# A change to a kernel

A Trainium2 kernel in Tile. Each change is traced through the code before it is run; then its result is given, and at the end why.

## The inputs

From the reference program:

~~~python
D_MODEL = 1024
BATCH = 1
SEQ = 512
DEPTH = 2
GRID_W = 64
CTX_LEN = 256
D_FF = 2752
N_MOD = 9
EPS = 1e-6
D_FOURIER = D_MODEL // 2
FOURIER_CH = 128
FOURIER_GROUPS = D_FOURIER // FOURIER_CH
D_SGU = D_MODEL // 2
SGU_CH = 128
SGU_GROUPS = D_SGU // SGU_CH
CHUNK = 128
HEAD_DIM = 128
N_HEADS = D_MODEL // HEAD_DIM
N_KV_HEADS = 2
GROUP = N_HEADS // N_KV_HEADS
ROPE_AXIS_DIM = HEAD_DIM // 2
ROPE_THETA = 10000.0
Q_BLOCK = 128
kernel_name = "hybrid_fnet_gmlp_gqa_dit_prefix"
_drawn_inputs = setup_inputs
def setup_inputs(seed: int = 0) -> dict:
    key = jax.random.key(seed)
    ks = jax.random.split(key, 24)
    n_even = (DEPTH + 1) // 2
    n_odd = DEPTH // 2
    def nrm(k, shape, fan_in, s=1.0):
        return s * jax.random.normal(k, shape, jnp.float32) * (fan_in ** -0.5)
    def gain(k, shape):
        return 1.0 + 0.05 * jax.random.normal(k, shape, jnp.float32)
    return {
        "x": jax.random.normal(ks[0], (BATCH, SEQ, D_MODEL), jnp.float32),
        "c": jax.random.normal(ks[1], (BATCH, D_MODEL), jnp.float32),
        "ctx": jax.random.normal(ks[2], (BATCH, CTX_LEN, D_MODEL), jnp.float32),
        "c_ctx": jax.random.normal(ks[3], (D_MODEL,), jnp.float32),
        "w_mod": nrm(ks[4], (DEPTH, D_MODEL, N_MOD * D_MODEL), D_MODEL, 0.5),
        "b_mod": 0.02 * jax.random.normal(ks[5], (DEPTH, N_MOD * D_MODEL), jnp.float32),
        "g_ffn1": gain(ks[6], (DEPTH, D_MODEL)),
        "w_ffn1_gu": nrm(ks[7], (DEPTH, D_MODEL, 2 * D_FF), D_MODEL),
        "w_ffn1_down": nrm(ks[8], (DEPTH, D_FF, D_MODEL), D_FF),
        "g_mix": gain(ks[9], (DEPTH, D_MODEL)),
        "g_ffn2": gain(ks[10], (DEPTH, D_MODEL)),
        "w_ffn2_gu": nrm(ks[11], (DEPTH, D_MODEL, 2 * D_FF), D_MODEL),
        "w_ffn2_down": nrm(ks[12], (DEPTH, D_FF, D_MODEL), D_FF),
        "g_final": gain(ks[13], (D_MODEL,)),
        "w_in_ab": nrm(ks[14], (n_even, D_MODEL, D_FOURIER + 2 * D_SGU), D_MODEL),
        "g_v": gain(ks[15], (n_even, SGU_GROUPS, SGU_CH)),
        "w_s": nrm(ks[16], (n_even, SGU_GROUPS, CHUNK, CHUNK), CHUNK, 0.5),
        "b_s": 1.0 + 0.02 * jax.random.normal(ks[17], (n_even, SGU_GROUPS, CHUNK), jnp.float32),
        "w_out_ab": nrm(ks[18], (n_even, D_FOURIER + D_SGU, D_MODEL), D_FOURIER + D_SGU),
        "w_qkv": nrm(ks[19], (n_odd, D_MODEL, (N_HEADS + 2 * N_KV_HEADS) * HEAD_DIM), D_MODEL),
        "g_q": gain(ks[20], (n_odd, HEAD_DIM)),
        "g_k": gain(ks[21], (n_odd, HEAD_DIM)),
        "w_o": nrm(ks[22], (n_odd, N_HEADS * HEAD_DIM, D_MODEL), N_HEADS * HEAD_DIM),
    }
def setup_inputs(seed=0):
    import zlib
    import numpy as np
    out = dict(_drawn_inputs(seed))
    spreads = {}
    factors = {'ctx': 5.036,
     'g_ffn1': 5.199,
     'g_mix': 4.412,
     'g_ffn2': 5.621,
     'g_v': 8.0,
     'b_s': 8.0,
     'g_q': 8.0,
     'g_k': 8.0}
    for name, (base, spread) in spreads.items():
        noise = np.random.default_rng([zlib.crc32(name.encode()), seed]).standard_normal(out[name].shape)
        drawn = base * np.exp(spread * noise) if base else spread * noise
        out[name] = __import__('jax').numpy.asarray(drawn.astype(out[name].dtype))
    for name, factor in factors.items():
        out[name] = (out[name] * factor).astype(out[name].dtype)
    return out
~~~

## The kernel

This version passes the check below. Parts that the changes do not touch are left out, as marked.

~~~python
from contextlib import ExitStack, contextmanager
import concourse.bass as bass
import concourse.tile as tile
from concourse import mybir
from concourse._compat import with_exitstack
F32 = mybir.dt.float32
F32R = mybir.dt.float32r
AF = mybir.ActivationFunctionType
ALU = mybir.AluOpType
AX = mybir.AxisListType
P = 128
D = 1024
NK = D // P
SEQ = 512
CTX = 256
TOK = SEQ + CTX
DEPTH = 2
D_FF = 2752
NF = 22
HALF = 64
N_MOD = 9
EPS = 1e-6
HEADS = 8
ATT_SCALE = P ** -0.5
FSYM = 258
CHUNKS = [(0, 6), (6, 12), (12, 18), (18, 22)]
X = (0, SEQ)
LATER = 300
HOOK = 2
HK = (-1, -1, 1, 2, 3, 4, 2, 6)
ADDL = 3
STEPS = (8, 3, 2)
EARLY = 60
NSLOT = 36
UNIT = 1032
SLOT = 774
XA = (0, SEQ // 2)
XB = (SEQ // 2, SEQ // 2)
C = (SEQ, CTX)
@with_exitstack
def net(ctx: ExitStack, tc: tile.TileContext, a: dict, upto: int = 99):
    nc = tc.nc
    PSUM = bass.MemoryType.PSUM
    const = ctx.enter_context(tc.tile_pool(name="const", bufs=1))
    acts = ctx.enter_context(tc.tile_pool(name="acts", bufs=NSLOT))
    wraw = ctx.enter_context(tc.tile_pool(name="wraw", bufs=3))
    wsplit = ctx.enter_context(tc.tile_pool(name="wsplit", bufs=8))
    wsum = ctx.enter_context(tc.tile_pool(name="wsum", bufs=2))
    mraw = ctx.enter_context(tc.tile_pool(name="mraw", bufs=2))
    gdram = ctx.enter_context(tc.tile_pool(name="gdram", bufs=1, space=bass.MemoryType.DRAM))
    work = ctx.enter_context(tc.tile_pool(name="work", bufs=2))
    psum = {}
    @contextmanager
    def psum_pools(**kinds):
        with ExitStack() as es:
            for tag, (n, bufs) in kinds.items():
                psum[tag] = (es.enter_context(tc.tile_pool(name="ps" + tag, bufs=bufs, space=PSUM)), n)
            yield
    def ps_tile(tag):
        pool, n = psum[tag]
        return pool.tile([P, n * 512], F32, name="ps" + tag, tag=tag)
    std = dict(T=(3, 2), B=(1, 2))
    def banks():
        return ps_tile("T")
    def bank():
        return ps_tile("B")
    def slot(dt=F32, nm="S"):
        return acts.tile([P, SLOT], dt, name=nm, tag="S")[:, :TOK]
    def load_const(nm):
        t = const.tile(list(a[nm].shape), F32, name=nm)
        nc.sync.dma_start(out=t, in_=a[nm])
        return t
    sc = load_const("cvec")
    ident = load_const("ident")
    xs = [const.tile([P, TOK], F32, name=f"x{d}") for d in range(NK)]
    ones = const.tile([P, P], F32, name="ones")
    nc.vector.memset(ones, 1.0 / D)
    eps = const.tile([P, 1], F32, name="eps")
    nc.vector.memset(eps, EPS)
    nc.scalar.activation(sc, sc, AF.Silu)
    mods = [[const.tile([P, N_MOD * NK], F32, name=f"mod{l}{v}") for v in range(2)] for l in range(DEPTH)]
    def f32(t):
        return t.bitcast(F32)
    def split(hi, lo, src):
        nc.scalar.copy(hi, src)
        nc.vector.tensor_tensor(out=lo, in0=src, in1=f32(hi), op=ALU.subtract)
    def load_unit(srcs, n):
        raw = wraw.tile([P, UNIT], F32, name="raw", tag="raw")
        hi = wsplit.tile([P, UNIT], F32R, name="whi", tag="w")
        lo = wsplit.tile([P, UNIT], F32R, name="wlo", tag="w")
        rv, hv, lv = (t[:, :1024].rearrange("p (k n) -> p k n", n=n) for t in (raw, hi, lo))
        at = 0
        for src in srcs:
            kn = src.shape[1]
            nc.sync.dma_start(out=rv[:, at:at + kn], in_=src)
            at += kn
        split(hv[:, :at], lv[:, :at], rv[:, :at])
        return hv, lv
    def load_last(srcs, apart):
        kn = srcs[0].shape[1]
        raw = wraw.tile([P, UNIT], F32, name="raw", tag="raw")
        if apart:
            outs = [(slot(F32R, "dhi")[:, :kn * P], slot(F32R, "dlo")[:, :kn * P]) for _ in srcs]
        else:
            unit = [wsplit.tile([P, UNIT], F32R, name="w" + z, tag="w") for z in ("hi", "lo")]
            outs = [[t[:, z * kn * P:(z + 1) * kn * P] for t in unit] for z in range(2)]
        views = []
        for z, (src, out) in enumerate(zip(srcs, outs)):
            rv, hv, lv = (t.rearrange("p (k n) -> p k n", n=P) for t in (raw[:, z * kn * P:(z + 1) * kn * P], *out))
            nc.sync.dma_start(out=rv, in_=src)
            nc.scalar.copy(hv[:, :kn - 1], rv[:, :kn - 1])
            nc.scalar.copy(hv[0:HALF, kn - 1], rv[0:HALF, kn - 1])
            nc.gpsimd.memset(f32(hv[HALF:P, kn - 1]), 0.0)
            nc.scalar.copy(lv[:, kn - 1], rv[:, kn - 1])
            nc.vector.tensor_tensor(out=lv[:, :kn - 1], in0=rv[:, :kn - 1], in1=f32(hv[:, :kn - 1]), op=ALU.subtract)
            nc.vector.tensor_tensor(out=lv[HALF:P, kn - 1], in0=rv[HALF:P, kn - 1], in1=f32(lv[HALF:P, kn - 1]), op=ALU.subtract)
            views.append((hv, lv))
        return views
    def mm3(out, st, mv, first, last, lead=0):
        order = ((1, 0), (0, 0), (0, 1)) if lead == 0 else ((0, 1), (0, 0), (1, 0))
        for j, (x, y) in enumerate(order):
            nc.tensor.matmul(out=out, lhsT=st[x], rhs=mv[y], start=first and j == 0, stop=last and j == 2)
    def mod_load(l, cb, half):
        raws = []
        for k0 in range(0, NK, 3):
            n = min(3, NK - k0)
            t = slot(F32, "mraw0")[:, :n * 256].rearrange("p (k c) -> p k c", c=256)
            nc.sync.dma_start(out=t, in_=a["wmod"][l, cb][:, k0:k0 + n, half * 256:half * 256 + 256])
            raws += [t[:, k] for k in range(n)]
        return raws
    def mod_rows(raws):
        ps = bank()
        for j, r in enumerate(raws):
            for k in range(NK):
                nc.tensor.matmul(out=ps[0:2, j * 256:j * 256 + 256], lhsT=sc[:, k], rhs=r[k], start=k == 0, stop=k == NK - 1)
        row = work.tile([P, 512], F32, name="mrow", tag="sq")
        nc.scalar.copy(row[0:2], ps[0:2])
        return row
    def mod_cols(l, cbs, half, row):
        pt = bank()
        for t in range(4):
            nc.tensor.transpose(pt[:, 2 * t:2 * t + 2], row[0:2, t * P:(t + 1) * P], ident[0:2, 0:2])
        pv = pt[:, 0:8].rearrange("p (j t v) -> p j t v", t=2, v=2)
        for j, cb in enumerate(cbs):
            c = slice(cb * 4 + half * 2, cb * 4 + half * 2 + 2)
            for v in range(2):
                nc.vector.tensor_tensor(out=mods[l][v][:, c], in0=pv[:, j, :, v], in1=bmod[:, l, c], op=ALU.add)
    def mod_tile(l, j, vecs):
        raw = mraw.tile([P, UNIT], F32, name="mraw", tag="mraw")[:, :D]
        nc.sync.dma_start(out=raw, in_=a["wmodT"][l, j])
        for v in vecs:
            junk = work.tile([P, D], mybir.dt.bfloat16, name="sq", tag="sq")
            nc.vector.tensor_tensor_reduce(out=junk, in0=raw, in1=sb[:, v], scale=1.0, scalar=bmod[:, l, j:j + 1], op0=ALU.mult, op1=ALU.add,
                                           accum_out=mods[l][v][:, j:j + 1])
    class Background:
        def __init__(self):
            self.todo = []
        def add(self, l, cbs, vecs):
            for cb in cbs:
                self.todo += [(l, cb * 4 + t, vecs) for t in range(4)]
        def step(self, n=1):
            with tc.high_priority(offset=-LATER):
                while n and self.todo:
                    mod_tile(*self.todo.pop(0))
                    n -= 1
        def drain(self):
            self.step(10 ** 6)
    bg = Background()
    scales = {}
    def norm_scale(l, v, gi, m, upto=NK):
        if (l, v, gi) not in scales:
            scales[l, v, gi] = [const.tile([P, NK], F32, name=f"gs{l}{v}{gi}"), 0]
        t, have = scales[l, v, gi]
        if have < upto:
            nc.vector.scalar_tensor_tensor(out=t[:, have:upto], in0=mods[l][v][:, m * 8 + have:m * 8 + upto], scalar=1.0, in1=gn[:, gi, have:upto],
                                           op0=ALU.add, op1=ALU.mult)
            scales[l, v, gi][1] = upto
        return t
    def half_gate(l, v, m):
        t = const.tile([P, NK], F32, name=f"hg{l}{v}{m}")
        nc.vector.tensor_scalar(out=t, in0=mods[l][v][:, m * 8:m * 8 + 8], scalar1=0.5, scalar2=None, op0=ALU.mult)
        return t
    def rstd_newton(out, ms, r0, u):
        nc.scalar.activation(r0, ms, AF.Abs_reciprocal_sqrt, bias=eps)
        newton(out, ms, r0, u)
    def newton(out, ms, r0, u):
        nc.vector.scalar_tensor_tensor(out=u, in0=r0, scalar=-0.5, in1=r0, op0=ALU.mult, op1=ALU.mult)
        nc.vector.scalar_tensor_tensor(out=u, in0=ms, scalar=EPS, in1=u, op0=ALU.add, op1=ALU.mult)
        nc.vector.scalar_tensor_tensor(out=out, in0=u, scalar=1.5, in1=r0, op0=ALU.add, op1=ALU.mult)
    def early_table(src, func=AF.Abs_reciprocal_sqrt):
        t = work.tile([P, 1], F32, name="tab", tag="tab", bufs=1)
        nc.scalar.activation(t, src[:, 0:1], func, bias=eps)
    class Norm:
        def __init__(self, cols):
            self.c0, self.w = cols
            self.sum = work.tile([P, 512 if self.c0 == 0 else 256], F32, name="ssum", tag="ssumA" if self.c0 == 0 else "ssumB", bufs=1)
            self.n = 0
            self.more = []
            self.r = self.ms = None
        def add(self, d, apart=False):
            src = xs[d][:, self.c0:self.c0 + self.w]
            if self.n == 0:
                nc.scalar.activation(self.sum[:, :self.w], src, AF.Square)
            else:
                sq = work.tile([P, 512], F32, name="sq", tag="sq")
                nc.scalar.activation(sq[:, :self.w], src, AF.Square)
                if apart:
                    self.more.append(sq)
                else:
                    nc.vector.tensor_tensor(out=self.sum[:, :self.w], in0=self.sum[:, :self.w], in1=sq[:, :self.w], op=ALU.add)
            self.n += 1
        def mean(self):
            w = self.w
            self.ms = bank()[:, :w]
            parts = [self.sum, *self.more]
            for i, t in enumerate(parts):
                nc.tensor.matmul(out=self.ms, lhsT=ones, rhs=t[:, :w], start=i == 0, stop=i == len(parts) - 1)
            self.r0 = work.tile([P, 512], F32, name="sq", tag="sq")[:, :w]
            nc.scalar.activation(self.r0, self.ms, AF.Abs_reciprocal_sqrt, bias=eps)
        def root(self):
            w = self.w
            r = work.tile([P, 512 if self.c0 == 0 else 256], F32, name="rstd", tag="rstdA" if self.c0 == 0 else "rstdB", bufs=1)
            newton(r[:, :w], self.ms, self.r0, self.sum[:, :w])
            self.r = r
        def rstd(self):
            self.mean()
            self.root()
    def normalise(norm, h, gs, shift, d0=0, d1=NK):
        c0, w = norm.c0, norm.w
        t = {}
        for s in range(d0, d1 + 3):
            if s < d1:
                t[s] = slot(F32, "t")[:, :w]
                nc.vector.tensor_tensor(out=t[s], in0=xs[s][:, c0:c0 + w], in1=norm.r[:, :w], op=ALU.mult)
            d = s - 1
            if d0 <= d < d1:
                nc.scalar.activation(t[d], t[d], AF.Identity, scale=gs[:, d:d + 1], bias=shift[:, d:d + 1])
            d = s - 2
            if d0 <= d < d1:
                if d not in h:
                    h[d] = (slot(F32R, "hhi"), slot(F32R, "hlo"))
                nc.scalar.copy(h[d][0][:, c0:c0 + w], t[d])
            d = s - 3
            if d0 <= d < d1:
                hi, lo = cut(h[d], c0, w)
                nc.vector.tensor_tensor(out=lo, in0=t[d], in1=f32(hi), op=ALU.subtract)
    def cut(pair, c0, w):
        return (pair[0][:, c0:c0 + w], pair[1][:, c0:c0 + w])
    def load_gu(i, f):
        if f == NF - 1:
            return [load_unit([a["wgut"][i]], P)]
        return [load_unit([a["wgu"][i, f, o]], P) for o in range(2)]
    def forms(i, f):
        raws = []
        for o in range(2):
            raw = wraw.tile([P, UNIT], F32, name="raw", tag="raw")
            nc.sync.dma_start(out=raw[:, :1024].rearrange("p (k n) -> p k n", n=P), in_=a["wgu"][i, f, o])
            raws += [raw[:, :512], raw[:, 512:1024]]
        a11, a12, a21, a22 = raws
        sa, sb_ = (wsum.tile([P, UNIT], F32, name="s", tag="s") for _ in range(2))
        s1, s2, s3, s4 = sa[:, :512], sa[:, 512:1024], sb_[:, :512], sb_[:, 512:1024]
        w = []
        def part(src):
            t = wsplit.tile([P, UNIT], F32R, name="wf", tag="w")
            split(t[:, :512], t[:, 512:1024], src)
            w.append((t[:, :512], t[:, 512:1024]))
        part(a11)
        nc.vector.tensor_tensor(out=s1, in0=a21, in1=a22, op=ALU.add)
        part(s1)
        nc.vector.tensor_tensor(out=s2, in0=s1, in1=a11, op=ALU.subtract)
        part(s2)
        part(a12)
        nc.vector.tensor_tensor(out=s3, in0=a11, in1=a21, op=ALU.subtract)
        part(s3)
        nc.vector.tensor_tensor(out=s4, in0=a12, in1=s2, op=ALU.subtract)
        part(s4)
        part(a22)
        return w
    def moving(h, hw):
        out = []
        for k in range(NK // 2):
            t = []
            for z in (k, k + NK // 2):
                t.append(slot(F32, "t"))
                nc.vector.tensor_tensor(out=t[-1][:, :2 * hw], in0=f32(h[z][0][:, :2 * hw]), in1=f32(h[z][1][:, :2 * hw]), op=ALU.add)
            (b11, b12), (b21, b22) = ((x[:, :hw], x[:, hw:2 * hw]) for x in t)
            u, v = slot(F32, "t"), slot(F32, "t")
            t1, t3, t2, t4 = u[:, :hw], u[:, hw:2 * hw], v[:, :hw], v[:, hw:2 * hw]
            nc.vector.tensor_tensor(out=t1, in0=b12, in1=b11, op=ALU.subtract)
            nc.vector.tensor_tensor(out=t3, in0=b22, in1=b12, op=ALU.subtract)
            nc.vector.tensor_tensor(out=t2, in0=b22, in1=t1, op=ALU.subtract)
            nc.vector.tensor_tensor(out=t4, in0=b21, in1=t2, op=ALU.subtract)
            pairs = []
            for x in (u, v):
                pairs.append((slot(F32R, "thi"), slot(F32R, "tlo")))
                split(*(z[:, :2 * hw] for z in pairs[-1]), x[:, :2 * hw])
            one, two = (lambda p: cut(p, 0, hw)), (lambda p: cut(p, hw, hw))
            out.append([one(h[k]), one(pairs[0]), one(pairs[1]), one(h[k + NK // 2]), two(pairs[0]), two(h[k + NK // 2]), two(pairs[1])])
        return out
    def seven(w, b, ps, gf, hw, fresh):
        pa, pm, pe = (ps[:, z * 512:z * 512 + hw] for z in range(3))
        t = slot(F32, "pu")
        p5, u2 = t[:, :hw], t[:, hw:2 * hw]
        def product(j, out, first):
            for k in range(NK // 2):
                st = [z[:, k * P:(k + 1) * P] for z in w[j]]
                for n, (x, y) in enumerate(((1, 0), (0, 0), (0, 1))):
                    nc.tensor.matmul(out=out, lhsT=st[x], rhs=b[k][j][y], start=first and k == n == 0, stop=k == 3 and n == 2, skip_group_check=True)
        if fresh:
            nc.tensor.matmul(out=pm, lhsT=w[0][0][:, :P], rhs=b[0][0][0], start=True, stop=True, skip_group_check=True)
        product(0, pa, True)
        product(1, pe, True)
        nc.scalar.copy(pm, pa)
        product(2, pm, False)
        nc.scalar.copy(p5, pe)
        product(3, pa, False)
        nc.scalar.copy(u2, pm)
        product(4, pm, False)
        nc.scalar.activation(gf[:, :hw], pa, AF.Silu)
        product(5, pe, False)
        nc.vector.tensor_tensor(out=p5, in0=pm, in1=p5, op=ALU.add)
        product(6, pm, False)
        nc.vector.tensor_tensor(out=gf[:, hw:2 * hw], in0=pe, in1=u2, op=ALU.add)
        nc.scalar.activation(gf[:, hw:2 * hw], gf[:, hw:2 * hw], AF.Silu)
        nc.vector.tensor_tensor(out=gf[:, :hw], in0=pm, in1=gf[:, :hw], op=ALU.mult)
        nc.vector.tensor_tensor(out=gf[:, hw:2 * hw], in0=p5, in1=gf[:, hw:2 * hw], op=ALU.mult)
    def ffn(l, which, h, groups, bg_steps, first=None, last=None, after=None, pre={}, hooks={}):
        i = l * 2 + which
        first, last = first or groups, last or groups
        wd = groups[-1][0] + groups[-1][1]
        gd = {}
        def keep_g(f, gf):
            rows = P if f < NF - 1 else HALF
            gd[f] = gdram.tile([P, TOK], F32, name=f"g{f}", tag=f"g{f}")
            nc.sync.dma_start(out=gd[f][:rows, :wd], in_=gf[:rows, :wd])
        def plain(fs, gs):
            ws, gfs, pss = {}, {}, {}
            for f in fs:
                if f in pre:
                    ws[f] = pre[f]
                else:
                    with tc.high_priority(offset=EARLY if len(fs) == 2 else 0):
                        ws[f] = load_gu(i, f)
                gfs[f], pss[f] = slot(F32, "gf"), banks()
            def place(f, c0, n):
                ps = pss[f]
                return (ps[:, c0:c0 + n], ps[:, 512 + c0:512 + c0 + n]) if c0 < SEQ else (ps[:, 1024:1024 + n], ps[:, 1280:1280 + n])
            def mac(f, o, k, c0, n):
                w = ws[f][o]
                mm3(place(f, c0, n)[o], (w[0][:, k], w[1][:, k]), cut(h[k], c0, n), k == 0, k == NK - 1)
            for c0, n in gs:
                if len(fs) == 2 and c0 < SEQ:
                    for part in [fs] if c0 == 0 else [(f,) for f in fs]:
                        for k in range(NK):
                            if c0 == 0 and k in hooks:
                                hooks[k]()
                            for f in part:
                                for o in range(2):
                                    mac(f, o, k, c0, n)
                else:
                    for f in fs:
                        for o in reversed(range(len(ws[f]))):
                            for k in range(NK):
                                mac(f, o, k, c0, n)
            for f in fs:
                for c0, n in gs:
                    gp, up = place(f, c0, n)
                    if f == NF - 1:
                        gp, up = gp[HALF:P], gp[0:HALF]
                    gv = gfs[f][:gp.shape[0], c0:c0 + n]
                    nc.scalar.activation(gv, gp, AF.Silu)
                    nc.vector.tensor_tensor(out=gv, in0=up, in1=gv, op=ALU.mult)
                keep_g(f, gfs[f])
                bg.step(bg_steps)
        plain((0, 1), first)
        b = moving(h, wd // 2)
        two = [banks(), banks()]
        for f in range(2, NF - 1):
            w = forms(i, f)
            gf = slot(F32, "gf")
            seven(w, b, two[f % 2], gf, wd // 2, f < 4)
            keep_g(f, gf)
            bg.step(bg_steps)
        plain((NF - 1,), groups)
        hg = {v: half_gate(l, v, which * 6 + 2) for v in {int(c0 >= SEQ) for c0, _ in groups}}
        for f0, f1 in CHUNKS:
            gt = {}
            for f in range(f0, f1):
                rows = P if f < NF - 1 else HALF
                gf = slot(F32, "gr")
# ... lines 391 to 397 left out
            def down(w, c0, n, o, fs):
                for f in range(f0, f1)[fs]:
                    st, mv = (w[0][:, f - f0], w[1][:, f - f0]), cut(gt[f], c0, n)
                    if f < NF - 1:
                        mm3(o, st, mv, f == f0, f == f1 - 1)
                    else:
                        for z in (1, 0):
                            nc.tensor.matmul(out=o, lhsT=st[z], rhs=mv[z], start=False, stop=z == 0)
            if f1 < NF:
                for dp in range(4):
                    w = [load_unit([a["wdn"][i, dp * 2 + dd, :, f0:f1]], P) for dd in range(2)]
                    project(dp, w, groups, down, hg)
                    bg.step(bg_steps)
            else:
                us = [load_last([a["wdn"][i, dp * 2 + dd, :, f0:f1] for dd in range(2)], dp >= 2) for dp in range(4)]
                for gi, g in enumerate(last):
                    for dp in range(4):
                        project(dp, us[dp], [g], down, hg)
                        after.passed(gi, dp, (1 - gi) * 4 + 3 - dp)
    def project(dp, w, groups, body, gates):
        ps = banks()
        outs = []
        for c0, n in groups:
            at, pitch = (c0, 512) if c0 < SEQ else (1024, 256)
            o = [ps[:, at + dd * pitch:at + dd * pitch + n] for dd in range(2)]
            for terms in (slice(0, -1), slice(-1, None)) if c0 < SEQ else (slice(None),):
                for dd in (1, 0):
                    body(w[dd], c0, n, o[dd], terms)
            outs += [(dp * 2 + dd, c0, n, o[dd]) for dd in (1, 0)]
        for d, c0, n, o in outs:
            xv = xs[d][:, c0:c0 + n]
            nc.vector.scalar_tensor_tensor(out=xv, in0=o, scalar=gates[int(c0 >= SEQ)][:, d:d + 1], in1=xv, op0=ALU.mult, op1=ALU.add)
    def out_proj(wname, feats, groups, gates, after):
        def body(w, c0, n, o, ks):
            for k in range(NK)[ks]:
                mm3(o, (w[0][:, k], w[1][:, k]), cut(feats[k], c0, n), k == 0, k == NK - 1)
        ws = {}
        order = ((0, 0), (0, 1), (1, 0), (1, 1), (2, 0), (3, 0), (2, 1), (3, 1))
        for j, (dp, gi) in enumerate(order):
            if gi == 0:
                ws[dp] = [load_unit([a[wname][dp * 2 + dd]], P) for dd in range(2)]
            project(dp, ws[dp], [groups[gi]], body, gates)
            after.passed(gi, dp, 7 - j)
    def load_nat(src):
        u = [load_unit([src[:, 4 * z:4 * z + 4]], 256) for z in (1, 0)][::-1]
        return [(u[k // 4][0][:, k % 4], u[k // 4][1][:, k % 4]) for k in range(NK)]
    def proj_nat(jobs, h, tiles, hooks={}, beside=()):
        pss = [banks() for _ in jobs]
        nb = tiles // 2
        at = lambda j, t: pss[j][:, (t % nb) * 512 + (t // nb) * 256:(t % nb) * 512 + (t // nb) * 256 + 256]
        outer = nb if len(jobs) > 1 else 0
        order = [(j, t, k) for k in range(NK) for j in range(len(jobs)) for t in range(outer)]
        order += [(j, t, k) for j in range(len(jobs)) for t in range(outer, tiles) for k in range(NK)]
        for i, (j, t, k) in enumerate(order):
            if (j, t) == (0, 0) and k in hooks:
                hooks[k]()
            if beside and i % (len(order) // len(beside)) == 4:
                beside[i // (len(order) // len(beside))]()
            mm3(at(j, t), cut(h[k], t * P, P), jobs[j][0][k], k == 0, k == NK - 1, 1)
        for j, (_, evac) in enumerate(jobs):
            v = pss[j][:, :nb * 512].rearrange("p (t z g c) -> p g z t c", z=2, g=2, c=P)
            for g in range(2):
                evac(v[:, g], g)
    def like_ps(t, tiles):
        return t[:, :tiles * P].rearrange("p (z t c) -> p z t c", z=2, c=P)
    def keep(dt=F32):
        return mraw.tile([P, UNIT], dt, name="keep", tag="mraw")
    def row_const(t, nm):
        nc.sync.dma_start(out=t, in_=a[nm].partition_broadcast(P))
        return t
    def small(nm, n):
        return work.tile([P, n], F32, name=nm, tag=nm, bufs=1)
    def mean_sq(out, src, tiles):
        junk = (slot(F32, "junk") if tiles > 4 else work.tile([P, 512], F32, name="sq", tag="sq"))[:, :tiles * P]
        nc.scalar.activation(junk, src, AF.Square, scale=P ** -0.5)
        nc.vector.tensor_reduce(out=out, in_=junk.rearrange("p (t c) -> p t c", c=P), op=ALU.add, axis=AX.X)
    def table(nm, n, pool, tag, size, at=None, **kw):
        t = pool.tile([P, size], F32R, name=nm, tag=tag, **kw)
        src = a[nm] if at is None else a[nm][at]
        nc.gpsimd.dma_start(out=t[:, :n], in_=src)
        return t
    def mixer0(h, hooks):
        gv = row_const(slot(F32, "gv")[:, :512], "gv")
        ws = wsum.tile([P, UNIT], F32R, name="ws", tag="s")
        wst = slot(F32, "wst")[:, :512]
        nc.sync.dma_start(out=wst.rearrange("p (h q) -> p h q", q=P), in_=a["wsT"])
        split(ws[:, :512], ws[:, 512:1024], wst)
        wshi, wslo = (ws[:, i * 512:i * 512 + 512].rearrange("p (h q) -> p h q", q=P) for i in range(2))
        feats = [None] * NK
        ut, vt, rss, at = {}, {}, {}, {}
        def u_proj(pr, beside=()):
            def evac(ps, g):
                ut[pr * 2 + g] = slot(F32, "u")
                nc.scalar.activation(like_ps(ut[pr * 2 + g], 6), ps, AF.Gelu_apprx_tanh)
            proj_nat([(load_nat(a["wab"][2 + pr]), evac)], h, 6, beside=beside)
        def v_job(pr):
            def evac(ps, g):
                vt[pr * 2 + g] = slot(F32, "v")
                nc.scalar.activation(like_ps(vt[pr * 2 + g], 6), ps, AF.Gelu_apprx_tanh)
            with tc.high_priority(offset=EARLY):
                return load_nat(a["wab"][4 + pr]), evac
        def a_proj(pr, beside=()):
            def evac(ps, g):
                at[pr * 2 + g] = (slot(F32R, "ahi"), slot(F32R, "alo"))
                split(*(like_ps(z, 6) for z in at[pr * 2 + g]), ps)
            proj_nat([(load_nat(a["wab"][pr]), evac)], h, 6, beside=beside)
        def sgu_in(hd):
            v = vt[hd]
            for t in range(6):
                p = v[:, t * P:(t + 1) * P]
                nc.vector.scalar_tensor_tensor(out=p, in0=p, scalar=rss[:, hd * 6 + t:hd * 6 + t + 1], in1=gv[:, hd * P:(hd + 1) * P],
                                               op0=ALU.mult, op1=ALU.mult)
            vt[hd] = (slot(F32R, "vhi"), slot(F32R, "vlo"))
            split(*vt[hd], v)
        def sgu(hd):
            pss = [bank()[:, :384] for _ in range(2)]
            half = lambda t, z: t[:, z * 384:z * 384 + 384]
            for z in range(2):
                mm3(pss[z], (wshi[:, hd], wslo[:, hd]), [half(t, z) for t in vt[hd]], True, True, 1)
            for z in range(2):
                u = half(ut[hd], z)
                nc.vector.scalar_tensor_tensor(out=u, in0=pss[z], scalar=bs[:, hd:hd + 1], in1=u, op0=ALU.add, op1=ALU.mult)
        def sgu_out(hd):
            feats[4 + hd] = (slot(F32R, "fhi"), slot(F32R, "flo"))
            pss = [bank() for _ in range(2)]
            for t in range(6):
                nc.tensor.transpose(pss[t // 3][:, t % 3 * P:(t % 3 + 1) * P], ut[hd][:, t * P:(t + 1) * P], ident)
            for z in range(2):
                split(*cut(feats[4 + hd], z * 384, 384), pss[z][:, :384])
        proj_nat([v_job(0), v_job(1)], h, 6, hooks)
        ss = small("vss", 24)
        for hd in range(4):
            mean_sq(ss[:, hd * 6:hd * 6 + 6], vt[hd], 6)
        rss = small("vrs", 24)
        rstd_newton(rss, ss, small("vr0", 24), small("vu0", 24))
        u_proj(0)
        for hd in range(4):
            sgu_in(hd)
        part = lambda f, hd: lambda: f(hd)
        u_proj(1, [part(sgu, 0), part(sgu, 1)])
        tx = [[table("tx_hi", 1032, mraw, "mraw", UNIT, at=z) for z in range(2)]]
        cc = table("ccs", 512, acts, "S", SLOT)
        a_proj(0, [part(sgu_out, 0), part(sgu, 2), part(sgu_out, 1), part(sgu, 3)])
        tx.append([table("tx_lo", 1032, wsplit, "w", UNIT, at=z) for z in range(2)])
        tcx = table("tc", 1032, wsplit, "w", UNIT)
        a_proj(1)
        css = [[cc[:, 256 * z + s * P:256 * z + s * P + P] for z in range(2)] for s in range(2)]
# ... lines 545 to 547 left out
        def dft_tokens(g):
# ... lines 549 to 554 left out
            hi, lo = (acts.tile([P, SLOT], F32R, name="cs", tag="S")[:, :3 * FSYM] for _ in range(2))
# ... lines 556 to 558 left out
        def dft_channels(g):
# ... lines 560 to 565 left out
            q = work.tile([P, 512], F32, name="fq", tag="sq")
# ... lines 567 to 583 left out
    def attention(h, hooks):
        misc = const.tile([P, 384], F32, name="amisc")
        gq, gk = row_const(misc[:, :P], "gq"), row_const(misc[:, P:2 * P], "gk")
        qss, qscale, u1, u2 = (misc[:, 256 + 32 * z:288 + 32 * z] for z in range(4))
# ... lines 588 to 601 left out
        def rope_apply(src, z):
            c_, s_ = rope[z + "cos"], rope[z + "sin"]
            tmp = work.tile([P, 512], F32, name="rt", tag="sq")
# ... lines 605 to 612 left out
        def evac_k(ps, g):
            kn[g] = slot(F32, "kn")
            nc.scalar.copy(like_ps(kn[g], 6), ps)
        def evac_v(ps, g):
            vn[g] = (slot(F32R, "vhi"), slot(F32R, "vlo"))
            split(*(like_ps(z, 6) for z in vn[g]), ps)
        with tc.high_priority(offset=EARLY):
# ... lines 620 to 635 left out
        def turn_k(g):
            kT[g] = (slot(F32R, "kThi"), slot(F32R, "kTlo"))
            pss = [bank() for _ in range(2)]
            for t in range(6):
                nc.tensor.transpose(pss[t // 3][:, t % 3 * P:(t % 3 + 1) * P], kn[g][:, t * P:(t + 1) * P], ident)
            for z in range(2):
                split(*cut(kT[g], z * 384, 384), pss[z][:, :384])
# ... lines 643 to 645 left out
            def evac(ps, g):
                qt = slot(F32, "qn")[:, :512]
                qns[qp * 2 + g] = qt
                nc.scalar.copy(like_ps(qt, 4), ps)
# ... lines 650 to 655 left out
        def post_q(hd):
            qr = qns[hd]
            rope_apply(qr, "q")
            for t in range(4):
                qt = qr[:, t * P:(t + 1) * P]
                nc.scalar.activation(qt, qt, AF.Copy, scale=qscale[:, hd * 4 + t:hd * 4 + t + 1])
        feats, qs, soft, parts = {}, {}, {}, {}
        def turn_q(hd):
            qs[hd] = (slot(F32R, "qhi"), slot(F32R, "qlo"))
            ps = bank()
            for t in range(4):
                nc.tensor.transpose(ps[:, t * P:(t + 1) * P], qns[hd][:, t * P:(t + 1) * P], ident)
            split(*cut(qs[hd], *X), ps)
        def scores(hd, half):
            st = work.tile([P, 8], F32, name="st", tag="st", bufs=3)
# ... lines 671 to 687 left out
        def turn_p(hd, half):
            pts = soft.pop((hd, half))
            parts[hd, half] = []
            for kp in range(3):
                if kp != 1:
                    unit = [wsplit.tile([P, UNIT], F32R, name="p" + z, tag="w") for z in ("hi", "lo")]
# ... lines 694 to 701 left out
        def values(hd, half):
            if half == 0:
                feats[hd] = (slot(F32R, "ohi"), slot(F32R, "olo"))
            po = bank()
            for k, p in enumerate(parts.pop((hd, half))):
                mm3(po[:, :256], cut(vn[hd // 4], k * P, P), p, k == 0, k == 5)
            split(*cut(feats[hd], half * 256, 256), po[:, :256])
        part = lambda f, *z: lambda: f(*z)
# ... lines 710 to 720 left out
        pools.enter_context(psum_pools(A=(2, 2), B=(1, 4)))
# ... lines 722 to 737 left out
        return [feats[hd] for hd in range(HEADS)]
    def sh(l, v, m):
        return mods[l][v][:, m * 8:m * 8 + 8]
    class Stage:
        def __init__(self, l, gi, m, groups, func=AF.Silu):
            self.l, self.gi, self.m, self.func = l, gi, m, func
            self.norms = [Norm(g) for g in groups]
            self.h = {}
            self.hooks = {HOOK: self.late}
            self.made = 0
        def passed(self, gi, dp, left):
            x, c = self.norms
            if (gi, dp) == (0, 0):
                for n in self.norms:
                    norm_scale(self.l, int(n.c0 >= SEQ), self.gi, self.m + 1)
            if gi == 0 or left > ADDL:
                for d in (dp * 2 + 1, dp * 2):
                    self.norms[gi].add(d)
            if (gi, dp) == (0, 1):
                early_table(x.sum)
            if left <= 3 and x.n == NK and x.ms is None:
                x.mean()
            elif x.ms is not None and x.r is None:
                x.root()
            if left <= 2 and x.r is not None and self.made < STEPS[left]:
                self.make(x, self.made, STEPS[left])
                self.made = STEPS[left]
        def late(self):
            c = self.norms[1]
            for d in range(c.n, NK):
                c.add(d)
            c.rstd()
            if self.func:
                early_table(c.r0, self.func)
            self.make(c)
        def make(self, n, d0=0, d1=NK):
            v = int(n.c0 >= SEQ)
            normalise(n, self.h, norm_scale(self.l, v, self.gi, self.m + 1, d1), sh(self.l, v, self.m), d0, d1)
    both = [X, C]
    pools = ctx.enter_context(ExitStack())
    pools.enter_context(psum_pools(**std))
    raws = {}
    def mods_load(half, blocks):
        for cb in blocks:
            raws[cb, half] = mod_load(0, cb, half)
    rows = {}
    def mods_rows(half, blocks):
        rows[blocks, half] = mod_rows([raws[cb, half] for cb in blocks])
    def mods_make(half, blocks, d0):
        mod_cols(0, blocks, half, rows[blocks, half])
        st.make(st.norms[0], d0, d0 + 2)
    st = Stage(0, 0, 0, both)
# ... lines 790 to 795 left out
    pre = {0: load_gu(0, 0), 1: load_gu(0, 1)}
# ... lines 797 to 802 left out
    sb = const.tile([P, 2, D], F32, name="sb")
# ... lines 804 to 808 left out
    hooks = {}
    for k, f in ((HK[0], lambda: mods_rows(1, (0, 2))), (HK[1], lambda: mods_make(1, (0, 2), 2)), (HK[2], lambda: mods_rows(0, (1, 3))),
                 (HK[3], lambda: mods_make(0, (1, 3), 4)), (HK[4], lambda: mods_rows(1, (1, 3))), (HK[5], lambda: mods_make(1, (1, 3), 6)), (HK[6], lambda: [st.norms[1].add(d) for d in range(NK)]), (HK[7], st.late)):
        hooks.setdefault(k, []).append(f)
    for f in hooks.pop(-1, []):
        f()
    hooks = {k: lambda fs=fs: [f() for f in fs] for k, fs in hooks.items()}
    bg.add(0, range(4, 18), (0, 1))
    nxt = Stage(0, 2, 3, both, AF.Gelu_apprx_tanh)
    ffn(0, 0, st.h, both, 2, pre=pre, after=nxt, hooks=hooks)
    bg.drain()
    if upto >= 1:
        st = nxt
        feats = mixer0(st.h, st.hooks)
        nxt = Stage(0, 4, 6, both)
        out_proj("wout", feats, both, [sh(0, 0, 5), sh(0, 1, 5)], nxt)
    if upto >= 2:
        st = nxt
        bg.add(1, range(0, 10), (0, 1))
        bg.add(1, range(10, 18), (0,))
        nxt = Stage(1, 1, 0, both)
        ffn(0, 1, st.h, both, 2, after=nxt, hooks=st.hooks)
        bg.drain()
    if upto >= 3:
        st = nxt
        nxt = Stage(1, 3, 3, both, None)
        ffn(1, 0, st.h, both, 0, after=nxt, hooks=st.hooks)
    if upto >= 4:
        st = nxt
        feats = attention(st.h, st.hooks)
        nxt = Stage(1, 5, 6, [XA, XB])
        out_proj("wo", feats, [XA, XB], [sh(1, 0, 5)], nxt)
    if upto >= 5:
        st = nxt
        class Final:
            def __init__(self):
                self.norms = [Norm(XA), Norm(XB)]
                self.t = [[], []]
            def passed(self, gi, dp, left):
                n = self.norms[gi]
                t = slot(F32, "ot")[:, :2 * n.w].rearrange("p (d c) -> p d c", d=2)
                for d in (dp * 2 + 1, dp * 2):
                    n.add(d, left == 0)
                for d in (dp * 2 + 1, dp * 2):
                    nc.scalar.activation(t[:, d % 2], xs[d][:, n.c0:n.c0 + n.w], AF.Copy, scale=gn[:, 6, d:d + 1])
                self.t[gi].append(t)
                if (gi, dp) == (0, 1):
                    early_table(n.sum)
                if left == 3:
                    self.norms[0].mean()
                elif left == 2:
                    self.norms[0].root()
                elif left == 0:
                    n.rstd()
                    for gi in range(2):
                        self.out(gi)
            def out(self, gi):
                n = self.norms[gi]
                for dp, t in enumerate(self.t[gi]):
                    nc.vector.tensor_tensor(out=t, in0=t, in1=n.r[:, None, :n.w].to_broadcast([P, 2, n.w]), op=ALU.mult)
                    nc.sync.dma_start(out=a["outT"][2 * dp * P:(2 * dp + 2) * P, n.c0:n.c0 + n.w].rearrange("(d p) c -> p d c", p=P), in_=t)
        ffn(1, 1, st.h, [X], 0, first=[XA, XB], last=[XA, XB], after=Final(), hooks=st.hooks)
    if upto < 6:
        for d in range(NK):
            nc.sync.dma_start(out=a["outT"][d * P:(d + 1) * P], in_=xs[d][:, :512])
def tables():
    import numpy as np
    def parts(t):
        t = np.asarray(t, np.float64)
        bits = t.astype(np.float32).view(np.uint32).astype(np.uint64)
        bits = ((bits + 0x7FF + ((bits >> 12) & 1)) >> 12) << 12
        hi = bits.astype(np.uint32).view(np.float32)
        return hi, (t - hi).astype(np.float32)
# ... lines 882 to 899 left out
    sgn = np.tile(np.repeat([-1.0, 1.0], 32), 2)
# ... lines 901 to 923 left out
    tiles = lambda w, n: w.reshape(NK, P, -1, n).transpose(2, 1, 0, 3)
# ... lines 925 to 936 left out
def kernel(**inputs):
# ... lines 938 to 942 left out
    aps = {n: nc.dram_tensor(n, v.shape, mybir.dt.from_np(v.dtype), kind="ExternalInput").ap() for n, v in arrays.items()}
    aps["outT"] = nc.dram_tensor("outT", (D, SEQ), F32, kind="ExternalOutput").ap()
# ... lines 945 to 949 left out
~~~

## The check

Each version is built for the chip and then run in the instruction-level simulator with its race detector on. The run must end, and the outputs must be finite and agree with the reference within bounds. A version can fail by a data race, a semaphore race, a deadlock, NaN or inf, wrong values, a read of memory that it has not written, or a refusal by the build. The simulator fills memory that was never written with NaN and refuses most reads of bytes that still belong to an earlier tile. Tile gives a tile its slot at its first write; tiles of one tag take their slots in the order in which the code first writes them, while other ready work may be reordered; a deadlock over slots is found when the kernel is built.

## Change 1, to the kernel above

~~~diff
--- before.py
+++ after.py
@@ -31,7 +31,7 @@
 ADDL = 3
 STEPS = (8, 3, 2)
 EARLY = 60
-NSLOT = 36
+NSLOT = 37
 UNIT = 1032
 SLOT = 774
 XA = (0, SEQ // 2)
@@ -44,8 +44,7 @@
     const = ctx.enter_context(tc.tile_pool(name="const", bufs=1))
     acts = ctx.enter_context(tc.tile_pool(name="acts", bufs=NSLOT))
     wraw = ctx.enter_context(tc.tile_pool(name="wraw", bufs=3))
-    wsplit = ctx.enter_context(tc.tile_pool(name="wsplit", bufs=8))
-    wsum = ctx.enter_context(tc.tile_pool(name="wsum", bufs=2))
+    wsplit = ctx.enter_context(tc.tile_pool(name="wsplit", bufs=10))
     mraw = ctx.enter_context(tc.tile_pool(name="mraw", bufs=2))
     gdram = ctx.enter_context(tc.tile_pool(name="gdram", bufs=1, space=bass.MemoryType.DRAM))
     work = ctx.enter_context(tc.tile_pool(name="work", bufs=2))
@@ -225,12 +224,17 @@
         def rstd(self):
             self.mean()
             self.root()
-    def normalise(norm, h, gs, shift, d0=0, d1=NK):
+    def normalise(norm, h, gs, shift, d0=0, d1=NK, ts=None):
         c0, w = norm.c0, norm.w
         t = {}
         for s in range(d0, d1 + 3):
             if s < d1:
-                t[s] = slot(F32, "t")[:, :w]
+                if ts is None:
+                    t[s] = slot(F32, "t")[:, :w]
+                else:
+                    if s not in ts:
+                        ts[s] = slot(F32, "t")
+                    t[s] = ts[s][:, c0:c0 + w]
                 nc.vector.tensor_tensor(out=t[s], in0=xs[s][:, c0:c0 + w], in1=norm.r[:, :w], op=ALU.mult)
             d = s - 1
             if d0 <= d < d1:
@@ -257,37 +261,31 @@
             nc.sync.dma_start(out=raw[:, :1024].rearrange("p (k n) -> p k n", n=P), in_=a["wgu"][i, f, o])
             raws += [raw[:, :512], raw[:, 512:1024]]
         a11, a12, a21, a22 = raws
-        sa, sb_ = (wsum.tile([P, UNIT], F32, name="s", tag="s") for _ in range(2))
-        s1, s2, s3, s4 = sa[:, :512], sa[:, 512:1024], sb_[:, :512], sb_[:, 512:1024]
-        w = []
-        def part(src):
-            t = wsplit.tile([P, UNIT], F32R, name="wf", tag="w")
-            split(t[:, :512], t[:, 512:1024], src)
-            w.append((t[:, :512], t[:, 512:1024]))
-        part(a11)
-        nc.vector.tensor_tensor(out=s1, in0=a21, in1=a22, op=ALU.add)
-        part(s1)
-        nc.vector.tensor_tensor(out=s2, in0=s1, in1=a11, op=ALU.subtract)
-        part(s2)
-        part(a12)
-        nc.vector.tensor_tensor(out=s3, in0=a11, in1=a21, op=ALU.subtract)
-        part(s3)
-        nc.vector.tensor_tensor(out=s4, in0=a12, in1=s2, op=ALU.subtract)
-        part(s4)
-        part(a22)
+        w = [wsplit.tile([P, UNIT], F32R, name="wf", tag="w") for _ in range(7)]
+        w = [(t[:, :512], t[:, 512:1024]) for t in w]
+        def total(out, x, y, op):
+            nc.vector.tensor_tensor(out=out, in0=x, in1=y, op=op)
+            return out
+        split(*w[0], a11)
+        s3 = total(a11, a11, a21, ALU.subtract)
+        split(*w[1], s3)
+        s1 = total(a21, a21, a22, ALU.add)
+        split(*w[5], a22)
+        s2 = total(a22, a22, s3, ALU.subtract)
+        split(*w[2], s2)
+        split(*w[3], a12)
+        split(*w[4], s1)
+        s4 = total(a12, a12, s2, ALU.subtract)
+        split(*w[6], s4)
         return w
-    def moving(h, hw):
+    def moving(ts, h, hw):
         out = []
         for k in range(NK // 2):
-            t = []
-            for z in (k, k + NK // 2):
-                t.append(slot(F32, "t"))
-                nc.vector.tensor_tensor(out=t[-1][:, :2 * hw], in0=f32(h[z][0][:, :2 * hw]), in1=f32(h[z][1][:, :2 * hw]), op=ALU.add)
-            (b11, b12), (b21, b22) = ((x[:, :hw], x[:, hw:2 * hw]) for x in t)
+            (b11, b12), (b21, b22) = ((x[:, :hw], x[:, hw:2 * hw]) for x in (ts.pop(k), ts.pop(k + NK // 2)))
             u, v = slot(F32, "t"), slot(F32, "t")
             t1, t3, t2, t4 = u[:, :hw], u[:, hw:2 * hw], v[:, :hw], v[:, hw:2 * hw]
+            nc.vector.tensor_tensor(out=t3, in0=b22, in1=b12, op=ALU.subtract)
             nc.vector.tensor_tensor(out=t1, in0=b12, in1=b11, op=ALU.subtract)
-            nc.vector.tensor_tensor(out=t3, in0=b22, in1=b12, op=ALU.subtract)
             nc.vector.tensor_tensor(out=t2, in0=b22, in1=t1, op=ALU.subtract)
             nc.vector.tensor_tensor(out=t4, in0=b21, in1=t2, op=ALU.subtract)
             pairs = []
@@ -295,12 +293,12 @@
                 pairs.append((slot(F32R, "thi"), slot(F32R, "tlo")))
                 split(*(z[:, :2 * hw] for z in pairs[-1]), x[:, :2 * hw])
             one, two = (lambda p: cut(p, 0, hw)), (lambda p: cut(p, hw, hw))
-            out.append([one(h[k]), one(pairs[0]), one(pairs[1]), one(h[k + NK // 2]), two(pairs[0]), two(h[k + NK // 2]), two(pairs[1])])
+            out.append([one(h[k]), two(pairs[0]), one(pairs[1]), one(h[k + NK // 2]), one(pairs[0]), two(pairs[1]), two(h[k + NK // 2])])
         return out
     def seven(w, b, ps, gf, hw, fresh):
         pa, pm, pe = (ps[:, z * 512:z * 512 + hw] for z in range(3))
         t = slot(F32, "pu")
-        p5, u2 = t[:, :hw], t[:, hw:2 * hw]
+        p7, u2 = t[:, :hw], t[:, hw:2 * hw]
         def product(j, out, first):
             for k in range(NK // 2):
                 st = [z[:, k * P:(k + 1) * P] for z in w[j]]
@@ -312,19 +310,20 @@
         product(1, pe, True)
         nc.scalar.copy(pm, pa)
         product(2, pm, False)
-        nc.scalar.copy(p5, pe)
+        nc.scalar.copy(p7, pe)
         product(3, pa, False)
         nc.scalar.copy(u2, pm)
         product(4, pm, False)
         nc.scalar.activation(gf[:, :hw], pa, AF.Silu)
         product(5, pe, False)
-        nc.vector.tensor_tensor(out=p5, in0=pm, in1=p5, op=ALU.add)
+        nc.vector.tensor_tensor(out=p7, in0=pm, in1=p7, op=ALU.add)
         product(6, pm, False)
-        nc.vector.tensor_tensor(out=gf[:, hw:2 * hw], in0=pe, in1=u2, op=ALU.add)
-        nc.scalar.activation(gf[:, hw:2 * hw], gf[:, hw:2 * hw], AF.Silu)
-        nc.vector.tensor_tensor(out=gf[:, :hw], in0=pm, in1=gf[:, :hw], op=ALU.mult)
-        nc.vector.tensor_tensor(out=gf[:, hw:2 * hw], in0=p5, in1=gf[:, hw:2 * hw], op=ALU.mult)
-    def ffn(l, which, h, groups, bg_steps, first=None, last=None, after=None, pre={}, hooks={}):
+        nc.vector.tensor_tensor(out=u2, in0=pe, in1=u2, op=ALU.add)
+        nc.vector.tensor_tensor(out=gf[:, :hw], in0=u2, in1=gf[:, :hw], op=ALU.mult)
+        nc.scalar.activation(gf[:, hw:2 * hw], pm, AF.Silu)
+        nc.vector.tensor_tensor(out=gf[:, hw:2 * hw], in0=p7, in1=gf[:, hw:2 * hw], op=ALU.mult)
+    def ffn(l, which, st, groups, steps, first=None, last=None, after=None, pre={}, hooks={}):
+        h = st.h
         i = l * 2 + which
         first, last = first or groups, last or groups
         wd = groups[-1][0] + groups[-1][1]
@@ -354,6 +353,8 @@
                         for k in range(NK):
                             if c0 == 0 and k in hooks:
                                 hooks[k]()
+                                if st.norms[1].r is not None and not b:
+                                    b.extend(moving(st.ts, h, wd // 2))
                             for f in part:
                                 for o in range(2):
                                     mac(f, o, k, c0, n)
@@ -371,16 +372,16 @@
                     nc.scalar.activation(gv, gp, AF.Silu)
                     nc.vector.tensor_tensor(out=gv, in0=up, in1=gv, op=ALU.mult)
                 keep_g(f, gfs[f])
-                bg.step(bg_steps)
+        b = []
         plain((0, 1), first)
-        b = moving(h, wd // 2)
         two = [banks(), banks()]
         for f in range(2, NF - 1):
             w = forms(i, f)
             gf = slot(F32, "gf")
             seven(w, b, two[f % 2], gf, wd // 2, f < 4)
             keep_g(f, gf)
-            bg.step(bg_steps)
+            if 3 < f < NF - 2:
+                bg.step(steps[0])
         plain((NF - 1,), groups)
         hg = {v: half_gate(l, v, which * 6 + 2) for v in {int(c0 >= SEQ) for c0, _ in groups}}
         for f0, f1 in CHUNKS:
@@ -407,9 +408,10 @@
                 for dp in range(4):
                     w = [load_unit([a["wdn"][i, dp * 2 + dd, :, f0:f1]], P) for dd in range(2)]
                     project(dp, w, groups, down, hg)
-                    bg.step(bg_steps)
+                    if (f0, dp) < (12, 2):
+                        bg.step(steps[1])
             else:
-                us = [load_last([a["wdn"][i, dp * 2 + dd, :, f0:f1] for dd in range(2)], dp >= 2) for dp in range(4)]
+                us = [load_last([a["wdn"][i, dp * 2 + dd, :, f0:f1] for dd in range(2)], dp >= 3) for dp in range(4)]
                 for gi, g in enumerate(last):
                     for dp in range(4):
                         project(dp, us[dp], [g], down, hg)
@@ -478,11 +480,12 @@
         return t
     def mixer0(h, hooks):
         gv = row_const(slot(F32, "gv")[:, :512], "gv")
-        ws = wsum.tile([P, UNIT], F32R, name="ws", tag="s")
         wst = slot(F32, "wst")[:, :512]
         nc.sync.dma_start(out=wst.rearrange("p (h q) -> p h q", q=P), in_=a["wsT"])
-        split(ws[:, :512], ws[:, 512:1024], wst)
-        wshi, wslo = (ws[:, i * 512:i * 512 + 512].rearrange("p (h q) -> p h q", q=P) for i in range(2))
+        wsp = wsplit.tile([P, UNIT], F32R, name="ws", tag="w")
+        wsp = [wsp[:, :512], wsp[:, 512:1024]]
+        split(*wsp, wst)
+        wshi, wslo = (t.rearrange("p (h q) -> p h q", q=P) for t in wsp)
         feats = [None] * NK
         ut, vt, rss, at = {}, {}, {}, {}
         def u_proj(pr, beside=()):
@@ -525,16 +528,19 @@
             for z in range(2):
                 split(*cut(feats[4 + hd], z * 384, 384), pss[z][:, :384])
         proj_nat([v_job(0), v_job(1)], h, 6, hooks)
+        bg.step(4)
         ss = small("vss", 24)
         for hd in range(4):
             mean_sq(ss[:, hd * 6:hd * 6 + 6], vt[hd], 6)
         rss = small("vrs", 24)
         rstd_newton(rss, ss, small("vr0", 24), small("vu0", 24))
         u_proj(0)
+        bg.step(5)
         for hd in range(4):
             sgu_in(hd)
         part = lambda f, hd: lambda: f(hd)
         u_proj(1, [part(sgu, 0), part(sgu, 1)])
+        bg.drain()
         tx = [[table("tx_hi", 1032, mraw, "mraw", UNIT, at=z) for z in range(2)]]
         cc = table("ccs", 512, acts, "S", SLOT)
         a_proj(0, [part(sgu_out, 0), part(sgu, 2), part(sgu_out, 1), part(sgu, 3)])
@@ -743,6 +749,7 @@
             self.l, self.gi, self.m, self.func = l, gi, m, func
             self.norms = [Norm(g) for g in groups]
             self.h = {}
+            self.ts = {} if gi in (0, 1, 4, 5) else None
             self.hooks = {HOOK: self.late}
             self.made = 0
         def passed(self, gi, dp, left):
@@ -772,7 +779,7 @@
             self.make(c)
         def make(self, n, d0=0, d1=NK):
             v = int(n.c0 >= SEQ)
-            normalise(n, self.h, norm_scale(self.l, v, self.gi, self.m + 1, d1), sh(self.l, v, self.m), d0, d1)
+            normalise(n, self.h, norm_scale(self.l, v, self.gi, self.m + 1, d1), sh(self.l, v, self.m), d0, d1, self.ts)
     both = [X, C]
     pools = ctx.enter_context(ExitStack())
     pools.enter_context(psum_pools(**std))
@@ -815,8 +822,7 @@
     hooks = {k: lambda fs=fs: [f() for f in fs] for k, fs in hooks.items()}
     bg.add(0, range(4, 18), (0, 1))
     nxt = Stage(0, 2, 3, both, AF.Gelu_apprx_tanh)
-    ffn(0, 0, st.h, both, 2, pre=pre, after=nxt, hooks=hooks)
-    bg.drain()
+    ffn(0, 0, st, both, (1, 2), pre=pre, after=nxt, hooks=hooks)
     if upto >= 1:
         st = nxt
         feats = mixer0(st.h, st.hooks)
@@ -827,12 +833,11 @@
         bg.add(1, range(0, 10), (0, 1))
         bg.add(1, range(10, 18), (0,))
         nxt = Stage(1, 1, 0, both)
-        ffn(0, 1, st.h, both, 2, after=nxt, hooks=st.hooks)
-        bg.drain()
+        ffn(0, 1, st, both, (1, 2), after=nxt, hooks=st.hooks)
     if upto >= 3:
         st = nxt
         nxt = Stage(1, 3, 3, both, None)
-        ffn(1, 0, st.h, both, 0, after=nxt, hooks=st.hooks)
+        ffn(1, 0, st, both, (1, 2), after=nxt, hooks=st.hooks)
     if upto >= 4:
         st = nxt
         feats = attention(st.h, st.hooks)
@@ -867,7 +872,7 @@
                 for dp, t in enumerate(self.t[gi]):
                     nc.vector.tensor_tensor(out=t, in0=t, in1=n.r[:, None, :n.w].to_broadcast([P, 2, n.w]), op=ALU.mult)
                     nc.sync.dma_start(out=a["outT"][2 * dp * P:(2 * dp + 2) * P, n.c0:n.c0 + n.w].rearrange("(d p) c -> p d c", p=P), in_=t)
-        ffn(1, 1, st.h, [X], 0, first=[XA, XB], last=[XA, XB], after=Final(), hooks=st.hooks)
+        ffn(1, 1, st, [X], (0, 0), first=[XA, XB], last=[XA, XB], after=Final(), hooks=st.hooks)
     if upto < 6:
         for d in range(NK):
             nc.sync.dma_start(out=a["outT"][d * P:(d + 1) * P], in_=xs[d][:, :512])
~~~

### Trace

1. Hunks in order.
- `NSLOT` 36 to 37 (tag S); `wsum` removed, `wsplit` 8 to 10 (tag w).
- `normalise` gains `ts`, which keeps the t tiles, one per k across groups.
- `forms`: seven w tiles; sums written in place in the `raw` tiles.
- `moving` reads `ts` instead of hi+lo; operand list reordered.
- `seven`: combination reordered; banks pa, pm, pe unchanged.
- `ffn` takes `st`; `moving` is called inside the hook; `bg.step` counts change.
- `load_last` apart only for dp 3.
- `mixer0`: ws moves to tag w; `bg.step(4)`, `bg.step(5)`, `bg.drain()` added.
- `Stage.ts` for gi 0, 1, 4, 5; two `bg.drain()` calls removed.

2. Space. Removing `wsum` frees 2×4128 bytes; two more w slots take 2×4128. One more S slot adds 774×4 = 3096 bytes a partition, padded to 3104. The total cannot be formed, since the `const` lines are partly left out. A refusal for space stays possible.

3. Is the algebra right? Weights: s3 = a11−a21, s1 = a21+a22, s2 = a22−s3 = a21+a22−a11, s4 = a12−s2, as before. Each in-place write follows the last read of the old value: `split(*w[0], a11)` precedes the s3 write, s3 reads a21 before s1 overwrites it, `split(*w[5], a22)` precedes s2, and `split(*w[3], a12)` precedes s4. Tile tracks these dependencies.
Pairs: P0 = a11·b11, P1 = s3·t3, P2 = s2·t2, P3 = a12·b21, P4 = s1·t1, P5 = a22·t4, P6 = s4·b22.
- pa = P0+P3 is the gate, first half.
- u2 = P0+P2; u2+pe = P0+P2+P1+P5. In the old names this is U2 + s3t3 + a22t4, the old up first half (old pm).
- p7 = pm+P1 = U2 + s1t1 + s3t3, the old up second half.
- Final pm = U2 + s1t1 + s4b22, the old gate second half.
All four match. The `start` flags per bank are unchanged: products 0 and 1 start, and `fresh` sets the bits of pm before the ScalarE seed.

4. First-write order of tag w in `forms` is w0, w1, w5, w2, w3, w4, w6. Seven tiles are live against 10 slots. The next f's tiles wait only on products of the earlier f, whose seven tiles all hold slots. No cycle.

5. Is `ts` complete when `moving` runs? In ffn(0,0), norm 1 gets `r` at hook k=6 (`st.late`); X columns for d 6, 7 are made at hook 4, so all exist. In later stages `late` runs at k=2, and `passed` made all X at left=0 (`STEPS[0]` = 8). The C columns 512:768 go into the same tiles. For ffn(1,1), XA and XB cover 0:512 and hw = 256. `b = []` is bound before `plain` runs. The reads are covered.

6. Are modulation columns written before they are read? Layer 0 has 56 items, columns 16 to 71. ffn(0,0) steps for f 4..19 (16 items, up to column 31) before `half_gate` needs 16..23. The down steps number 4+4+2 = 10, each of 2 items, reaching column 51; the next Stage needs 24..39 and `out_proj` needs 40..47. mixer0 does 4, 5 and the remaining 11. Layer 1 has 72 items: ffn(0,1) does columns 0..35, and Stage(1,1,0) needs 0..15. ffn(1,0) has 36..51 done by f=19 and 52..71 in the down steps; Stage(1,3,3) needs 24..39. Vector 1 stops at column 39, and its last use is 24..39. All are written in time, and the `mraw` uses in mixer0 precede the `tx_hi` tables.

7. Tag w elsewhere. Last chunk: dp 0, 1, 2 take 6 slots. `out_proj` needs at most 12 tiles in order with dp 0 released after step (0,1): at (1,1) dp 1 is freed before dp 2 and 3 take 8. mixer0: `wsp` is held until `sgu(3)`, and the two v jobs take 8, so 9 of 10. `a_proj(1)` has 2+1+4. All fit.

8. Tag S at the moved `moving` call, for ffn(0,1). Live at hook k=2: h is 16 tiles, held until `plain((NF - 1,), groups)`. `ts` is 8 tiles. `gfs` are first written after the macs, so later in order. `feats` readers precede. That makes 24 of 37, leaving 13 free.
- k=0: u and v take 2 (26), ts0 and ts4 are freed after t4 (24). Pairs take 4 (28); u and v are freed after the splits (26).
- k=1: net +2 gives 28, peak 30. k=2 gives 30, k=3 gives 32.
The end state is h 16 + pairs 16 = 32. gfs take 2, `gf` and `pu` 2 each later. The old code held the same 32 with 36 slots. This closes.

9. Tag S earlier, while `ts` accumulates. In `passed`, `make` runs at left 2 (d 0..1), left 1 (d 2) and left 0 (d 3..7).
- During `out_proj`: feats hold 16 until the final project (3,1), which is issued before left=0. At left 1 there are 3 ts + 6 h + 16 = 25. At left 0 feats release independently. Fits.
- During the last ffn chunk before Stage(1,1,0): gt holds up to 8, plus `load_last` dp 3 with 4 tiles, plus 9. Fits. Lines 391 to 397 are left out.

10. Tag S in ffn(0,0). `mod_load` takes 3 slots per (cb, half), four blocks by two halves, up to 24 in all. The lines that place these loads (790 to 808) are left out. The old code released each t quickly; now up to 8 stay. Raws (1,(0,2)) are freed at hook −1, (0,(1,3)) at k=1, (1,(1,3)) at k=3. If all loads are first written early: after d 0..3 are made, h 8 + ts 4 + raws 12 = 24. If the d 0..1 tiles come behind all 24 raws, rows(0,(0,2)) frees 6 first: 18+6 = 24, then rows(1) frees 6, and d 2..3 add 6. At hook 2 raws are 6 with 18 others; at hook 4, 24. No shortage on the printed lines.

11. Does the hook block TensorE? `moving` is VectorE and ScalarE work on SBUF with operands from partition 0. It waits on `late`, whose matmul uses tag B and is issued earlier in the hook. The `mac` calls after it read h only. In ffn(1,1) the loop `for part in [fs] if c0 == 0` runs the hook once at k=2 for XA, and `not b` stops a repeat. The final `plain` has one f and no hooks.

12. `seven` neighbours. The VectorE read of pe (`u2 = pe + u2`) and the ScalarE read of pm use different banks. The Trainium skill, "PSUM — Partial Sum Buffer", allows one PSUM tensor input per VectorE instruction; each has at most one. Same-bank pairs lie inside one tile, which Tile serialises. The read `p7 = pm + p7` precedes product 6 by a tracked dependency.

13. Weighing. Algebra, background counts and slot counts all close. The riskiest new access is `moving` reading `ts` columns 512:768, closed by `self.make(c)` in `late` before the test `st.norms[1].r is not None`. The open risk is the extra 3104 bytes against an SBUF total that cannot be formed. The forecast is a pass, with a refusal for space second.

Verdict before the run: it passes the check (chance of passing: 66 in 100).

### Result

The version passed the check.

## Why change 1 passed

A near version deadlocked:

~~~text
DeadlockException: Deadlock detected!
Tile mraw_6086 (needed by I-6087, InstDMACopy from kernel.py::149) is waiting for a slot of tag 'mraw' (without tag= or offset=, a tile's tag is its name) of pool 'mraw' (bufs=2); all of that tag's slots are held by tx_hi_5867, tx_hi_5869.
Tile wlo_6701 (needed by I-6704, InstTensorTensor from kernel.py::85) is waiting for a slot of tag 'w' of pool 'wsplit' (bufs=10); all of that tag's slots are held by tc_6126, tx_lo_6122, tx_lo_6124, whi_6568, whi_6574, whi_6694, whi_6700, wlo_6569, wlo_6575, wlo_6695.
[cut]
~~~

From that version to this one:

~~~diff
--- before.py
+++ after.py
@@ -541,9 +541,8 @@
         part = lambda f, hd: lambda: f(hd)
         u_proj(1, [part(sgu, 0), part(sgu, 1)])
-        bg.step(5)
+        bg.drain()
         tx = [[table("tx_hi", 1032, mraw, "mraw", UNIT, at=z) for z in range(2)]]
         cc = table("ccs", 512, acts, "S", SLOT)
         a_proj(0, [part(sgu_out, 0), part(sgu, 2), part(sgu_out, 1), part(sgu, 3)])
-        bg.drain()
         tx.append([table("tx_lo", 1032, wsplit, "w", UNIT, at=z) for z in range(2)])
         tcx = table("tc", 1032, wsplit, "w", UNIT)
~~~

The change could most easily have broken at tag `mraw`, which has `bufs=2`. It moves background steps into `mixer0`, where each `mod_tile` takes a slot of that tag and the two `tx_hi` tables then hold both slots. The added `bg.drain()` stands before `table("tx_hi", 1032, mraw, "mraw", UNIT, at=z)`. The last 11 of the 56 items (56−16−20−4−5) are therefore first written while their readers, each a `tensor_tensor_reduce`, wait on nothing later. In the old code the steps of 2 inside `ffn(0, 0, ...)` had already written all 56 items before `mixer0`.

The near version steps 5 there and drains the other 6 after `a_proj(0, ...)`. The message shows `mraw_6086` waiting behind `tx_hi_5867` and `tx_hi_5869`. Their readers are likely the DFT matmuls (left out), which come after the drain. The cut message does not print the edge that closes the cycle. Likely it is the later work that follows the stuck `mod_tile` by tag order, since `junk` shares tag `sq` with `fq`. The tag w wait behind `tx_lo` and `tc` is likely a consequence.

The rule comes from the code and the message: when every slot of a tag is held, a new tile waits for a release, and that release never comes if the holders' readers wait for the new tile or for work behind it; here it is written before those holders. A deadlock found at build gives no program. This version on a chip: not run.

The trace in hindsight. The forecast was right. Step 6 decided it, noting that the `mraw` uses precede the `tx_hi` tables.
- Step 6, "its last use is 24..39": `half_gate(1, 1, 2)` reads 16..23 and the Stage reads 24..39, so the claim stands.
- Step 7, "`out_proj` needs at most 12 tiles": it loads 16 in all, 4 per dp. The peak is 8 live when dp 1 is freed first.
- Step 10, "(1,(1,3)) at k=3": `HK[4]` is 3, so the claim stands. "d 6, 7 at hook 4" in step 5 is right.
- Step 9, "`make` runs at left 2 (d 0..1), left 1 (d 2)": this holds after an `ffn` but not in `out_proj`. There the last X columns are added at (3,0), which is left 2, so `x.mean()` runs at left 2, `x.root()` at left 1, and d 0..2 are all made at left 1. The count of 25 at left 1 stands.

Steps 2, 9 and 10 rested on left-out lines. The pass settles the space doubt and the tag S counts.

To carry over. When deferred work that takes slots of a small tag is moved into a later phase, check that its last tile is written before long-lived tiles of that tag take every slot.
